# Eight-slot staging ring for the first four parts of the modulation weights, with a second SBUF buffer and recounted arrival semaphores

A Trainium2 kernel in raw Bass, reviewed for correctness before it was run.

## The reference

~~~python
import jax
import jax.numpy as jnp
from jax import lax
import numpy as np
D_MODEL = 2048
BATCH = 1
SEQ = 256
DEPTH = 1
CHUNK = 64
D_MIX = D_MODEL
N_GROUPS = 4
GROUP_W = D_MIX // N_GROUPS
HEAD_DIM = 64
A_HEADS = GROUP_W // HEAD_DIM
A_HEAD_DIM = HEAD_DIM
A_LORA_W = 64
A_LORA_A = 64
A_LORA_G = 128
A_GN_EPS = A_HEAD_DIM * 1e-5
B_HEADS = GROUP_W // HEAD_DIM
B_HEAD_DIM = HEAD_DIM
IDX_HEADS = 4
IDX_DIM = 64
TOPK_MAX = 256
Q_BLOCK = 128
C_HEADS = GROUP_W // HEAD_DIM
C_HEAD_DIM = HEAD_DIM
LEFT_CHUNKS = 8
REL_CLIP = 256
D_HEADS = GROUP_W // HEAD_DIM
D_KEY_DIM = HEAD_DIM // 2
D_VAL_DIM = HEAD_DIM
RET_GN_EPS = 1e-5
D_FF = 256 * ((8 * D_MODEL // 3 + 255) // 256)
CONV_W = 3
LN_EPS = 1e-5
DEEPNORM_ALPHA = (2 * DEPTH) ** 0.25
DEEPNORM_BETA = (8 * DEPTH) ** -0.25
A_SPLITS = (GROUP_W, GROUP_W, GROUP_W, A_LORA_W, A_LORA_A, A_LORA_G)
B_SPLITS = (GROUP_W, B_HEAD_DIM, B_HEAD_DIM, IDX_HEADS * IDX_DIM, IDX_DIM, IDX_HEADS)
C_SPLITS = (GROUP_W, GROUP_W, GROUP_W)
D_SPLITS = (D_HEADS * D_KEY_DIM, D_HEADS * D_KEY_DIM, GROUP_W, GROUP_W)
A_COLS = sum(A_SPLITS)
B_COLS = sum(B_SPLITS)
C_COLS = sum(C_SPLITS)
D_COLS = sum(D_SPLITS)
N_IN = A_COLS + B_COLS + C_COLS + D_COLS
kernel_name = 'hybrid_stream_encoder'
F32 = jnp.float32
def _split(x, sizes):
    return jnp.split(x, np.cumsum(sizes)[:-1].tolist(), axis=-1)
def _layer_norm(x, g, b):
    xf = x.astype(F32)
    mu = jnp.mean(xf, -1, keepdims=True)
    var = jnp.mean(jnp.square(xf - mu), -1, keepdims=True)
    return ((xf - mu) * lax.rsqrt(var + LN_EPS)).astype(x.dtype) * g + b
def _norm_last(y, eps):
    yf = y.astype(F32)
    mu = jnp.mean(yf, -1, keepdims=True)
    var = jnp.mean(jnp.square(yf - mu), -1, keepdims=True)
    return (yf - mu) * lax.rsqrt(var + eps)
def _shift_right(x):
    return jnp.pad(x, ((0, 0), (1, 0), (0, 0)))[:, :-1]
def _alibi_slopes(n):
    return 2.0 ** (-8.0 * jnp.arange(1, n + 1, dtype=F32) / n)
def _rwkv7_mix(p, mu, w0, w2, a0, a2, g2, k_k, k_a, r_k, ln_g, ln_b):
    bsz, t_len, _ = p.shape
    p = p + (_shift_right(p) - p) * mu
    r, k, v, wl, al, gl = _split(p, A_SPLITS)
    w_log = -jax.nn.softplus(-(w0 + jnp.tanh(wl) @ w2)) - 0.5
    decay = jnp.exp(-jnp.exp(w_log.astype(F32)))
    a = jax.nn.sigmoid(a0 + al @ a2)
    g = jax.nn.sigmoid(gl) @ g2
    hs = lambda z: z.reshape(bsz, t_len, A_HEADS, A_HEAD_DIM)
    kk = hs(k * k_k).astype(F32)
    kk = kk / jnp.maximum(jnp.sqrt(jnp.sum(kk * kk, -1, keepdims=True)), 1e-12)
    k = k * (1.0 + (a - 1.0) * k_a)
    r_h, k_h, v_h, a_h = hs(r), hs(k), hs(v), hs(a)
    seq = tuple(jnp.moveaxis(z.astype(F32), 1, 0) for z in
                (r_h, hs(decay), k_h, v_h, -kk, kk * a_h))
    def step(state, inp):
        r_t, w_t, k_t, v_t, a_t, b_t = inp
        sa = jnp.einsum('bhvk,bhk->bhv', state, a_t)
        state = (state * w_t[:, :, None, :] + sa[..., None] * b_t[:, :, None, :]
                 + v_t[..., None] * k_t[:, :, None, :])
        return state, jnp.einsum('bhvk,bhk->bhv', state, r_t)
    s0 = jnp.zeros((bsz, A_HEADS, A_HEAD_DIM, A_HEAD_DIM), F32)
    _, y = lax.scan(step, s0, seq)
    y = jnp.moveaxis(y, 0, 1)
    y = _norm_last(y, A_GN_EPS).reshape(bsz, t_len, GROUP_W) * ln_g + ln_b
    bonus = jnp.sum(r_h * k_h * r_k, -1, keepdims=True) * v_h
    return (y + bonus.reshape(bsz, t_len, GROUP_W)) * g
def _dsa_mix(q, k, v, qi, ki, wi):
    bsz, t_len, _ = q.shape
    topk = min(TOPK_MAX, t_len // 4)
    nb = t_len // Q_BLOCK
    q = jnp.moveaxis(q.reshape(bsz, nb, Q_BLOCK, B_HEADS, B_HEAD_DIM), 1, 0)
    qi = jnp.moveaxis(qi.reshape(bsz, nb, Q_BLOCK, IDX_HEADS, IDX_DIM), 1, 0)
    wi = jnp.moveaxis(wi.reshape(bsz, nb, Q_BLOCK, IDX_HEADS), 1, 0) * (IDX_HEADS ** -0.5)
    key_pos = jnp.arange(t_len)
    slopes = _alibi_slopes(B_HEADS)
    gather = jax.vmap(lambda table, idx: table[idx])
    def block(args):
        n, qb, qib, wib = args
        t = n * Q_BLOCK + jnp.arange(Q_BLOCK)
        limit = (t // CHUNK + 1) * CHUNK
        logits = jnp.einsum('bqhd,bsd->bqhs', qib, ki) * (IDX_DIM ** -0.5)
        score = jnp.einsum('bqhs,bqh->bqs', jax.nn.relu(logits), wib).astype(F32)
        score = jnp.where(key_pos[None, None, :] < limit[None, :, None], score, -jnp.inf)
        _, idx = lax.top_k(score, topk)
        sel_ok = idx < limit[None, :, None]
        k_sel = gather(k, idx)
        v_sel = gather(v, idx)
        s = jnp.einsum('bqhd,bqkd->bqhk', qb, k_sel).astype(F32) * (B_HEAD_DIM ** -0.5)
        dist = jnp.abs(t[None, :, None] - idx).astype(F32)
        s = s - slopes[None, None, :, None] * dist[:, :, None, :]
        s = jnp.where(sel_ok[:, :, None, :], s, -jnp.inf)
        pr = jax.nn.softmax(s, axis=-1).astype(v.dtype)
        return jnp.einsum('bqhk,bqkd->bqhd', pr, v_sel)
    out = lax.map(block, (jnp.arange(nb), q, qi, wi))
    return jnp.moveaxis(out, 0, 1).reshape(bsz, t_len, GROUP_W)
def _chunk_attn_mix(q, k, v, rel_bias):
    bsz, t_len, _ = q.shape
    nc = t_len // CHUNK
    band = (LEFT_CHUNKS + 1) * CHUNK
    pad = LEFT_CHUNKS * CHUNK
    q = jnp.moveaxis(q.reshape(bsz, nc, CHUNK, C_HEADS, C_HEAD_DIM), 1, 0)
    kp = jnp.pad(k.reshape(bsz, t_len, C_HEADS, C_HEAD_DIM), ((0, 0), (pad, 0), (0, 0), (0, 0)))
    vp = jnp.pad(v.reshape(bsz, t_len, C_HEADS, C_HEAD_DIM), ((0, 0), (pad, 0), (0, 0), (0, 0)))
    i = jnp.arange(CHUNK)[:, None]
    j = jnp.arange(band)[None, :]
    rel = jnp.clip(i - j + pad, -REL_CLIP, REL_CLIP) + REL_CLIP
    bias = rel_bias[:, rel].astype(F32)
    def chunk(args):
        n, qc = args
        kc = lax.dynamic_slice_in_dim(kp, n * CHUNK, band, axis=1)
        vc = lax.dynamic_slice_in_dim(vp, n * CHUNK, band, axis=1)
        s = jnp.einsum('bqhd,bkhd->bhqk', qc, kc).astype(F32) * (C_HEAD_DIM ** -0.5) + bias[None]
        ok = j >= pad - n * CHUNK
        s = jnp.where(ok[None, None], s, -jnp.inf)
        pr = jax.nn.softmax(s, axis=-1).astype(vc.dtype)
        return jnp.einsum('bhqk,bkhd->bqhd', pr, vc)
    out = lax.map(chunk, (jnp.arange(nc), q))
    return jnp.moveaxis(out, 0, 1).reshape(bsz, t_len, GROUP_W)
def _retention_mix(q, k, v, g):
    bsz, t_len, _ = q.shape
    nc = t_len // CHUNK
    q = q.reshape(bsz, nc, CHUNK, D_HEADS, D_KEY_DIM)
    k = k.reshape(bsz, nc, CHUNK, D_HEADS, D_KEY_DIM) * (D_KEY_DIM ** -0.5)
    v = v.reshape(bsz, nc, CHUNK, D_HEADS, D_VAL_DIM)
    log_gamma = jnp.log1p(-(2.0 ** (-5.0 - jnp.arange(D_HEADS, dtype=F32))))
    pos = jnp.arange(CHUNK, dtype=F32)
    diff = pos[:, None] - pos[None, :]
    intra_decay = jnp.where(diff >= 0, jnp.exp(log_gamma[:, None, None] * jnp.maximum(diff, 0.0)), 0.0)
    kv_decay = jnp.exp(log_gamma[:, None] * (CHUNK - 1 - pos)[None, :])
    q_decay = jnp.exp(log_gamma[:, None] * (pos + 1)[None, :])
    chunk_decay = jnp.exp(log_gamma * CHUNK)
    s = jnp.einsum('bnihd,bnjhd->bnhij', q, k).astype(F32) * intra_decay
    intra = jnp.einsum('bnhij,bnjhe->bnihe', s, v.astype(F32))
    kv = jnp.einsum('bnjhd,bnjhe,hj->nbhde', k.astype(F32), v.astype(F32), kv_decay)
    def step(state, kv_n):
        return state * chunk_decay[None, :, None, None] + kv_n, state
    r0 = jnp.zeros((bsz, D_HEADS, D_KEY_DIM, D_VAL_DIM), F32)
    _, r_prev = lax.scan(step, r0, kv)
    inter = jnp.einsum('bnihd,hi,nbhde->bnihe', q.astype(F32), q_decay, r_prev)
    y = _norm_last(intra + inter, RET_GN_EPS).reshape(bsz, t_len, GROUP_W)
    return y * jax.nn.silu(g)
def _causal_dwconv(x, w, b):
    out = lax.conv_general_dilated(
        x, w[:, None, :].astype(x.dtype), window_strides=(1,),
        padding=((CONV_W - 1, 0),), dimension_numbers=('NWC', 'WIO', 'NWC'),
        feature_group_count=x.shape[-1])
    return out + b
def setup_inputs(seed: int = 0) -> dict:
    key = jax.random.key(seed)
    ks = iter(jax.random.split(key, 32))
    nrm = lambda shape, scale: jax.random.normal(next(ks), shape, F32) * scale
    L = DEPTH
    return {
        'x': nrm((BATCH, SEQ, D_MODEL), 1.0),
        'c': nrm((BATCH, D_MODEL), 1.0),
        'w_mod': nrm((L, D_MODEL, 6 * D_MODEL), 0.2 * D_MODEL ** -0.5),
        'b_mod': nrm((L, 6 * D_MODEL), 0.01),
        'w_in': nrm((L, D_MODEL, N_IN), D_MODEL ** -0.5),
        'rwkv_mu': jax.random.uniform(next(ks), (L, A_COLS), F32),
        'rwkv_w0': jax.random.uniform(next(ks), (L, GROUP_W), F32, -6.0, 1.0),
        'rwkv_w2': nrm((L, A_LORA_W, GROUP_W), 0.1 * A_LORA_W ** -0.5),
        'rwkv_a0': nrm((L, GROUP_W), 0.1),
        'rwkv_a2': nrm((L, A_LORA_A, GROUP_W), 0.1 * A_LORA_A ** -0.5),
        'rwkv_g2': nrm((L, A_LORA_G, GROUP_W), A_LORA_G ** -0.5),
        'rwkv_kk': 0.85 + nrm((L, GROUP_W), 0.05),
        'rwkv_ka': 1.0 + nrm((L, GROUP_W), 0.05),
        'rwkv_rk': nrm((L, A_HEADS, A_HEAD_DIM), 0.1),
        'rwkv_ln_g': 1.0 + nrm((L, GROUP_W), 0.02),
        'rwkv_ln_b': nrm((L, GROUP_W), 0.02),
        'chunk_rel_bias': nrm((L, C_HEADS, 2 * REL_CLIP + 1), 0.1),
        'w_out': nrm((L, D_MIX, D_MODEL), DEEPNORM_BETA * D_MIX ** -0.5),
        'ln1_g': 1.0 + nrm((L, D_MODEL), 0.02),
        'ln1_b': nrm((L, D_MODEL), 0.02),
        'w_up': nrm((L, D_MODEL, 2 * D_FF), D_MODEL ** -0.5),
        'conv_w': nrm((L, CONV_W, D_FF), CONV_W ** -0.5),
        'conv_b': nrm((L, D_FF), 0.02),
        'w_down': nrm((L, D_FF, D_MODEL), DEEPNORM_BETA * D_FF ** -0.5),
        'ln2_g': 1.0 + nrm((L, D_MODEL), 0.02),
        'ln2_b': nrm((L, D_MODEL), 0.02),
    }
def reference(x, c, w_mod, b_mod, w_in, rwkv_mu, rwkv_w0, rwkv_w2, rwkv_a0, rwkv_a2,
              rwkv_g2, rwkv_kk, rwkv_ka, rwkv_rk, rwkv_ln_g, rwkv_ln_b, chunk_rel_bias,
              w_out, ln1_g, ln1_b, w_up, conv_w, conv_b, w_down, ln2_g, ln2_b):
    c_act = jax.nn.silu(c)
    for l in range(DEPTH):
        mod = c_act @ w_mod[l] + b_mod[l]
        sh1, sc1, gt1, sh2, sc2, gt2 = [m[:, None, :] for m in jnp.split(mod, 6, axis=-1)]
        h = x * (1.0 + sc1) + sh1
        proj = h @ w_in[l]
        p_a, p_b, p_c, p_d = _split(proj, (A_COLS, B_COLS, C_COLS, D_COLS))
        y_a = _rwkv7_mix(p_a, rwkv_mu[l], rwkv_w0[l], rwkv_w2[l], rwkv_a0[l], rwkv_a2[l],
                         rwkv_g2[l], rwkv_kk[l], rwkv_ka[l], rwkv_rk[l], rwkv_ln_g[l], rwkv_ln_b[l])
        qb, kb, vb, qib, kib, wib = _split(p_b, B_SPLITS)
        y_b = _dsa_mix(qb, kb, vb, qib, kib, wib)
        qc, kc, vc = _split(p_c, C_SPLITS)
        y_c = _chunk_attn_mix(qc, kc, vc, chunk_rel_bias[l])
        qd, kd, vd, gd = _split(p_d, D_SPLITS)
        y_d = _retention_mix(qd, kd, vd, gd)
        mix = jnp.concatenate([y_a, y_b, y_c, y_d], axis=-1) @ w_out[l]
        x = _layer_norm(DEEPNORM_ALPHA * x + (1.0 + gt1) * mix, ln1_g[l], ln1_b[l])
        h = x * (1.0 + sc2) + sh2
        gate, up = _split(h @ w_up[l], (D_FF, D_FF))
        f = jax.nn.silu(_causal_dwconv(gate, conv_w[l], conv_b[l])) * up
        x = _layer_norm(DEEPNORM_ALPHA * x + (1.0 + gt2) * (f @ w_down[l]), ln2_g[l], ln2_b[l])
    return x
_drawn_inputs = setup_inputs
def setup_inputs(seed=0):
    import zlib
    import numpy as np
    out = dict(_drawn_inputs(seed))
    spreads = {}
    factors = {'b_mod': 3.5,
     'rwkv_w2': 8.0,
     'rwkv_a0': 8.0,
     'rwkv_a2': 8.0,
     'rwkv_kk': 8.0,
     'rwkv_ka': 7.767,
     'rwkv_ln_g': 25.128,
     'rwkv_ln_b': 26.469,
     'chunk_rel_bias': 41.836,
     'ln1_g': 2.714,
     'ln1_b': 2.771,
     'conv_b': 8.0,
     'ln2_g': 22.997,
     'ln2_b': 22.07}
    for name, (base, spread) in spreads.items():
        noise = np.random.default_rng([zlib.crc32(name.encode()), seed]).standard_normal(out[name].shape)
        drawn = base * np.exp(spread * noise) if base else spread * noise
        out[name] = jnp.asarray(drawn.astype(out[name].dtype))
    for name, factor in factors.items():
        out[name] = (out[name] * factor).astype(out[name].dtype)
    return out
~~~

## The kernel before

This version passed the check below.

Parts that the change does not touch are left out, as marked.

~~~python
import concourse.bass as bass
from concourse import mybir
from contextlib import ExitStack
D, T, P = 2048, 256, 128
KT = D // P
CHUNK, HD = 64, 64
GW = 512
HEADS = GW // HD
D_FF = 256 * ((8 * D // 3 + 255) // 256)
FT = D_FF // P
A_COLS, B_COLS, C_COLS, D_COLS = 3 * GW + 256, GW + 2 * HD + 4 * 64 + 64 + 4, 3 * GW, 2 * 256 + 2 * GW
B0, C0, D0 = A_COLS, A_COLS + B_COLS, A_COLS + B_COLS + C_COLS
ALPHA = 2.0 ** 0.25
KAPPA = 0.6065306597126334
BIG = 1.0e30
TAKEN = -3.0e38
LN_EPS, A_EPS, RET_EPS = 1e-5, HD * 1e-5, 1e-5
TOPK = T // 4
RING = 4
AHEAD = 3
N_IN_BLOCKS, N_OUT_BLOCKS, N_UP, N_DOWN_BLOCKS = 12, 4, D_FF // 512, 4
CH_IN = KT // 2
CH_DOWN = FT // 2
N0_OUT = N_IN_BLOCKS * CH_IN
N0_UP = N0_OUT + N_OUT_BLOCKS * CH_IN
N0_DOWN = N0_UP + 2 * N_UP * CH_IN
N_ALL = N0_DOWN + N_DOWN_BLOCKS * CH_DOWN
MOD_W = 1024
MOD_PARTS = 6 * D // MOD_W
MODS_IN = (MOD_PARTS - 2) * KT
UP_MODS = 4
SH1, SC1, GT1, SH2, SC2, GT2 = (16 * i for i in range(6))
CF = dict(ident=0, ones=128, heads2=256, flip=384, decay=512)
CF_W = 512 + 1024
N_EVAC_IN = [4, 4, 4, 1, 2, 2, 2, 2, 2, 2, 2, 2]
LEVELS = 6
CB = dict(ident=0, level=128, level0t=128 + 7 * 128, su=128 + 8 * 128, iu=128 + 9 * 128,
          ret=128 + 10 * 128, slope=128 + 13 * 128, dist=128 + 21 * 128, band=128 + 24 * 128)
CB_W = 128 + 27 * 128
PR = dict(mu=0, w0=14, a0=18, kk=22, ka=26, rk=30, conv_b=34, conv2=34 + FT,
          conv0=128, conv1=128 + FT, ln1_g=128 + 2 * FT, ln1_b=128 + 2 * FT + 16)
RW = ["turn", "gram"] + [f"{s}{l}" for l in range(1, LEVELS + 1) for s in ("ld", "dx")] + \
     ["gram2", "rhs0", "sa0", "state", "rhs1", "sa1", "y1"]
RW_ACT = ["turned"] + [f"dt{l}" for l in range(2, LEVELS + 1)] + ["rhs0", "sa0", "y0", "rhs1", "sa1", "y1"]
RW_DVE = ["ar", "inv0"] + [f"{s}{l}" for l in range(1, LEVELS + 1) for s in ("x", "d")] + ["gf", "state"]
UNITS = HEADS // 2
GROUPS = 4
GROUP_CHUNKS = 7
FIRST_CHUNKS = (GROUPS - 1) * GROUP_CHUNKS
MODS_BESIDE_H = 2
K_BLOCK, R_BLOCK, V_BLOCK, QI_BLOCK, LORA = 0, 1, 2, 3, "lora"
A_TILES = {K_BLOCK: 4, LORA: 12, R_BLOCK: 0, V_BLOCK: 8}
def chunk_at(n):
    g, i = divmod(n, GROUP_CHUNKS)
    if g < GROUPS:
        b = [K_BLOCK, K_BLOCK, LORA, R_BLOCK, R_BLOCK, V_BLOCK, V_BLOCK][i]
        return (b, 4 * g, 4) if b == LORA else (b, 4 * g + 2 * (i in (1, 4, 6)), 2)
    if n < 4 * CH_IN:
        return QI_BLOCK, 4 * (n - GROUPS * GROUP_CHUNKS), 4
    b, j = divmod(n, CH_IN)
    return b, 2 * j, 2
DONE_IN = {23: K_BLOCK, 24: LORA, 26: R_BLOCK, 28: V_BLOCK, 32: QI_BLOCK} | \
          {CH_IN * (b + 1): b for b in range(4, N_IN_BLOCKS)}
DONE_AT = {b: n for n, b in DONE_IN.items()}
MIXED = {K_BLOCK: 0, LORA: 4, R_BLOCK: 6, V_BLOCK: 10}
EARLY = [11, 15]
SETUP = {(23, 1): "squares", (24, 1): "norms", (25, 0): "inverse 0", (25, 1): "inverse 1", (26, 1): "inverse 2",
         (27, 1): "inverse 3", (29, 1): "lora", (30, 1): "cumulate", (31, 1): "hats"}
RW_FROM = 33
RW_TO = RW_FROM + UNITS * len(RW) // 2
AT_FROM = RW_TO + 2
MIX = [("indexer", i) for i in range(4)] + [("attention", i) for i in range(2 * (HEADS + 2))] + \
      [("retention", i) for i in range(5)] + [("norm", i) for i in range(2)]
FINISH = ["sa0", "state", "rhs1", "y1"]
# ... lines 75 to 87 left out
    if n < RW_FROM:
        return int(n >= FIRST_CHUNKS and (half == 1 or n >= GROUPS * GROUP_CHUNKS))
    if n < RW_TO:
        u, stage = rw_stage(n, half)
        spare = u == 0 and stage in FINISH or u == UNITS - 1 and stage in ("rhs0", "sa1")
        return 2 if stage == "gram" else int(stage in ("turn", "gram2") or stage.startswith("dx") or spare)
    return (2 if (n, half) == (AT_FROM + 1, 0) else 1) if AT_FROM <= n < AT_FROM + 15 else 0
def mod_turns():
    turns, part, q = {}, 4, 4 * KT + MODS_BESIDE_H
    for k in range(2 * N_IN_BLOCKS * CH_IN):
        stage = (k - 2 * RW_FROM) % len(RW)
        free = k < 2 * (RW_FROM - 5) or (3 <= stage <= 12 if k < 2 * RW_TO else k < 2 * AT_FROM + 4)
        if part <= 7 and q >= (part + 1) * KT and free:
            turns[divmod(k, 2)] = part
            part += 1
        q += mods_at(*divmod(k, 2))
    assert part == 8 and q == MODS_IN, (part, q)
    return turns
def step(names, name, u):
    return u * len(names) + names.index(name) + 1
def encoder_layer(nc, x, c, w_mod, b_mod, w_in, rwkv_mu, rwkv_w0, rwkv_w2, rwkv_a0, rwkv_a2, rwkv_g2,
                  rwkv_kk, rwkv_ka, rwkv_rk, rwkv_ln_g, rwkv_ln_b, chunk_rel_bias, w_out, ln1_g, ln1_b,
                  w_up, conv_w, conv_b, w_down, ln2_g, ln2_b, const_f, const_b, out):
    f32, f32r, bf16 = mybir.dt.float32, mybir.dt.float32r, mybir.dt.bfloat16
    ALU, ACT, AX = mybir.AluOpType, mybir.ActivationFunctionType, mybir.AxisListType
    ds = bass.ds
    base = (nc.sbuf_base + 63) // 64 * 64
    def sb(name, shape, off_kb, dt=f32):
        return nc.alloc_sbuf_tensor_at(name, shape, dt, offset=base + int(off_kb * 1024))
    RAW = sb("RAW", [P, RING, 2, 512], 0)
    WHI = sb("WHI", [P, RING, 2, 512], 16, f32r)
    WLO = sb("WLO", [P, RING, 2, 512], 32, f32r)
    HHI = sb("HHI", [P, KT, T], 48, f32r)
    HLO = sb("HLO", [P, KT, T], 64, f32r)
    LN2G, LN2B = sb("LN2G", [P, D], 48), sb("LN2B", [P, D], 56)
    GB2, DGM2, ZT2 = sb("GB2", [P, D], 64), sb("DGM2", [P, 4, 512], 168), sb("ZT2", [P, 512], 76)
    FHI = sb("FHI", [P, FT, T], 80, f32r)
    FLO = sb("FLO", [P, FT, T], 80 + FT, f32r)
    MODR = sb("MODR", [P, RING, MOD_W], 80)
    ACC = sb("ACC", [P, 2, MOD_W], 96)
    PA = sb("PA", [P, 14, T], 104)
    DQK, DV, DG = sb("DQK", [P, 4, T], 104), sb("DV", [P, 2, GW], 108), sb("DG", [P, 2, GW], 112)
    BQ, BK = sb("BQ", [P, 4, T], 118), sb("BK", [P, 2, T], 122)
    BQI, BVW = sb("BQI", [P, 2, T], 124), sb("BVW", [P, 2, 68], 126)
    CQ, CK, CV = sb("CQ", [P, 4, T], 127), sb("CK", [P, 4, T], 131), sb("CV", [P, 2, GW], 135)
    W2A2, G2 = sb("W2A2", [P, GW], 139), sb("G2", [P, GW], 141)
    LNAG, LNAB = sb("LNAG", [P, GW], 147), sb("LNAB", [P, GW], 173)
    AL = sb("AL", [P, UNITS, T], 143)
    EM, SIG = sb("EM", [P, 2, P], 149), sb("SIG", [P, UNITS, T], 168.25)
    KKN, TA = sb("KKN", [P, T], 150), sb("TA", [P, T], 151)
    CU, EP = sb("CU", [P, 2, 129], 152), sb("EP", [P, 2, 129], 153.0625)
    LT, DI, DT = sb("LT", [P, 4, P], 154.25), sb("DI", [P, 4, P], 156.25), sb("DT", [P, 4, P], 158.25)
    XI, ET = sb("XI", [P, 4, P], 160.25), sb("ET", [P, 4, P], 162.25)
    GTR, FTR = sb("GTR", [P, 4, P], 154.25), sb("FTR", [P, 4, P], 156.25)
    VTA = sb("VTA", [P, 2, GW], 164.25)
    YSU, YSQ = sb("YSU", [P, 2, P], 175), sb("YSQ", [P, 2, GW], 168.25)
    MST = sb("MST", [P, HD], 172.5)
    TB, RK = sb("TB", [P, 2, 2, P], 180), sb("RK", [P, T], 182)
    RH, SA = sb("RH", [P, P], 183), sb("SA", [P, P], 183.5)
    AR, BH, KH = sb("AR", [P, 2, 2, P], 184), sb("BH", [P, T], 186), sb("KH", [P, T], 187)
    RN, SQ = sb("RN", [P, 4, T], 188), sb("SQ", [P, 4, T], 154.25)
    PB, PTB = sb("PB", [P, 2, 384], 147), sb("PTB", [P, 2, 384], 150)
    SC, RL, SEL = sb("SC", [P, 384], 153), sb("RL", [P, 2, T], 154.5), sb("SEL", [P, 384], 156.5, bf16)
    STD, BIA = sb("STD", [P, 2, 384], 157.25), sb("BIA", [P, HEADS, T], 160.25)
    X0, X1 = sb("X0", [P, 2, D], 176), sb("X1", [P, 2, D], 176)
    YG = [sb(f"Y{g}", [P, 2, GW], 176 + 4 * i) for i, g in enumerate("ABCD")]
    YA, YD = YG[0], YG[3]
    XT, HTMP = sb("XT", [P, KT, T], 120), sb("HTMP", [P, 4, T], 172)
    XR, GB1 = sb("XR", [P, 2, D], 104), sb("GB1", [P, D], 120)
    DGM1, ZT1 = sb("DGM1", [P, 4, 512], 128), sb("ZT1", [P, 512], 136)
    LN1G, LN1B = sb("LN1G", [P, D], 80), sb("LN1B", [P, D], 88)
    ACC2, MODR2 = sb("ACC2", [P, 2, MOD_W], 160), sb("MODR2", [P, RING, MOD_W], 144)
    CFT = sb("CFT", [P, CF_W], 192)
    PCOL, BMC, MC = sb("PCOL", [P, 256], 198), sb("BMC", [P, 96], 199), sb("MC", [P, 96], 199.5)
    SM = sb("SM", [P, 224], 199.875)
    CBT = sb("CBT", [P, CB_W], 200.75, bf16)
    PROW = sb("PROW", [P, 3, P], 172)
    GF, SF = sb("GF", [P, 4, T], 194), sb("SF", [P, 4, T], 201)
    def cf(name, n=128):
        return CFT[:, CF[name]:CF[name] + n]
    def cb(name, n=128, i=0):
        return CBT[:, CB[name] + i * 128:CB[name] + i * 128 + n]
    def pc(name, i=0):
        return PCOL[:, PR[name] + i:PR[name] + i + 1]
    def bc(ap, shape):
        return ap.unsqueeze(len(shape) - 1).broadcast_to(shape)
    IDENT, ONES, HEADS2, FLIP = cf("ident"), cf("ones"), cf("heads2"), cf("flip")
    IDB = cb("ident")
    OMU, CC = SM[:, 0:14], SM[:, 16:32]
    KMID, NKMID, IMID = SM[:, 32:34], SM[:, 34:36], SM[:, 36:38]
    BON = SM[:, 40:56]
    NM, SUM, REC = SM[:, 56:72], SM[:, 72:104], SM[:, 104:120]
    S1, S2, RS = SM[:, 120:136], SM[:, 136:152], SM[:, 152:168]
    W4, T8, CSG, EPS = SM[:, 168:176], SM[:, 176:184], SM[:, 184:200], SM[:, 200:203]
    CCOL, CC4 = SM[:, 204:220], SM[:, 184:188]
    BST, MV = SM[:, 56:104], SM[:, 104:112]
    SCG, SHB, CONV = SM[:, 120:136], SM[:, 136:152], SM[:, 152:168]
    with ExitStack() as ctx:
        def sem(name):
            return ctx.enter_context(nc.semaphore(name))
        G = [ctx.enter_context(nc.psum_tensor(f"G{i}", [P, 512], f32)) for i in range(4)]
        M = [ctx.enter_context(nc.psum_tensor(f"M{i}", [P, 512], f32)) for i in range(4)]
        raw_in = [sem(f"raw_in{i}") for i in range(RING)]
        mod_in = [sem(f"mod_in{i}") for i in range(RING)]
        hi_done, lo_done = sem("hi_done"), sem("lo_done")
        w_used = sem("w_used")
        evac = [sem("evac_even"), sem("evac_odd")]
        mod_done, mod_sum, mod_col = sem("mod_done"), sem("mod_sum"), sem("mod_col")
        c_in, cf_in, x_in, prow_in = sem("c_in"), sem("cf_in"), sem("x_in"), sem("prow_in")
        late_in, lnp_in, ln2_in, bias_in = sem("late_in"), sem("lnp_in"), sem("ln2_in"), sem("bias_in")
        pcol_pe, pcol_done, silu_c = sem("pcol_pe"), sem("pcol_done"), sem("silu_c")
        xt_pe, xt_act = sem("xt_pe"), sem("xt_act")
        h_new, h_hi, h_lo = sem("h_new"), sem("h_hi"), sem("h_lo")
        mixed, gates = sem("mixed"), sem("gates")
        kn_sq, kn_pe, kn_sqrt = sem("kn_sq"), sem("kn_pe"), sem("kn_sqrt")
        rw_pe, rw_act, rw_dve = sem("rw_pe"), sem("rw_act"), sem("rw_dve")
        lora_pe, prep_dve, prep_act = sem("lora_pe"), sem("prep_dve"), sem("prep_act")
        lnab_in = sem("lnab_in")
        centred, squared, var_sum, std_done = sem("centred"), sem("squared"), sem("var_sum"), sem("std_done")
        a_gate, a_done = sem("a_gate"), sem("a_done")
        ix_pe, ix_act, ix_dve, sel_done = sem("ix_pe"), sem("ix_act"), sem("ix_dve"), sem("sel_done")
        at_s, at_max, at_exp, at_turn, at_pt, at_pv, at_y = (sem("at_" + n) for n in
                                                            ("s", "max", "exp", "turn", "pt", "pv", "y"))
        ret_s, ret_m, ret_pv, ret_y, d_done = (sem("ret_" + n) for n in ("s", "m", "pv", "y", "done"))
        y_pe, y_hi, y_lo = sem("y_pe"), sem("y_hi"), sem("y_lo")
        gb_dve, gb_pe, gb_act = sem("gb_dve"), sem("gb_pe"), sem("gb_act")
        ln_var, ln_std, zn_done, zn_pe = sem("ln_var"), sem("ln_std"), sem("zn_done"), sem("zn_pe")
        x1_done = sem("x1_done")
        conv_cp, g_pre, g_sig = sem("conv_cp"), sem("g_pre"), sem("g_sig")
        f_hi, f_lo = sem("f_hi"), sem("f_lo")
        out_ready, out_sent, scaled = [sem("out_ready0"), sem("out_ready1")], sem("out_sent"), sem("scaled")
        dve_own, zeroed, evac_lora, rw_flip = sem("dve_own"), sem("zeroed"), sem("evac_lora"), sem("rw_flip")
        EV = []
        for b in range(N_IN_BLOCKS):
            EV.append(N_EVAC_IN[b] + (EV[b - 2] if b >= 2 else 0))
        EV0 = EV[-2:]
        EV1 = [EV0[0] + 4, EV0[1] + 4]
        EV2 = [EV1[0] + 4 * N_UP, EV1[1] + 2 * N_UP]
        def raw_count(n):
            double = sum(1 for m in range(n % RING, n + 1, RING) if m // CH_IN == 5)
            return 16 * (n // RING + 1 + double)
        RAW_SHIFT = raw_count(N0_OUT) - 16 * (N0_OUT // RING + 1)
        def pair(b):
            if b == V_BLOCK:
                return M[0], M[1]
            return (M[2],) if b == LORA else (G[2 * (b % 2)], G[2 * (b % 2) + 1])
        def out_pair(b):
            return G[2 * (b % 2)], G[2 * (b % 2) + 1]
        def wide(w, s):
            return w[:, s, :, :].rearrange("p k n -> p (k n)").rearrange("p (k n) -> p k n", k=4)
        def dup_views(dst, s):
            d, r = dst[:, s, :, :], RAW[:, s, :, :]
            two = lambda lo: r[:, :, lo:lo + 64].unsqueeze(2).broadcast_to((P, 2, 2, 64))
            return [(d[:, :, 0:128].rearrange("p k (a n) -> p k a n", a=2), two(0)),
                    (d[:, :, 128:256].rearrange("p k (a n) -> p k a n", a=2), two(128)),
                    (d[:, :, 256:320], r[:, :, 64:128]), (d[:, :, 320:324], r[:, :, 192:196])]
        block = ctx.enter_context(nc.Block())
        @block.sync
        def _(sp):
            sp.dma_start(CCOL, c.rearrange("a (p t) -> (a p) t", t=KT)).then_inc(c_in, 16)
            sp.dma_start(CFT[:, :], const_f).then_inc(cf_in, 16)
            xv = x.rearrange("a (t p) d -> (a p) t d", p=P)
            for t in range(2):
                sp.dma_start(X0[:, t, :], xv[:, t, :]).then_inc(x_in, 16)
            r128 = lambda ap: ap.rearrange("a (j p) -> (a j) p", p=P)
            cw = lambda i: conv_w[0, i, :].rearrange("(j p) -> j p", p=P)
            for g, name, src, n in [
                    (0, "mu", r128(rwkv_mu), 14), (0, "w0", r128(rwkv_w0), 4), (0, "a0", r128(rwkv_a0), 4),
                    (0, "kk", r128(rwkv_kk), 4), (0, "ka", r128(rwkv_ka), 4),
                    (0, "rk", rwkv_rk.rearrange("a (j h) d -> (a j) (h d)", h=2), 4),
                    (0, "conv_b", r128(conv_b), FT), (0, "conv2", cw(2), FT), (1, "conv0", cw(0), FT),
                    (1, "conv1", cw(1), FT), (1, "ln1_g", r128(ln1_g), KT), (1, "ln1_b", r128(ln1_b), KT)]:
                r = PR[name] - 128 * g
                sp.dma_start(PROW[r:r + n, g, :], src).then_inc(prow_in, 16)
            sp.dma_start(PROW[0:96, 2, :], r128(b_mod)).then_inc(prow_in, 16)
            wi, wo, wu, wd = (w[0].rearrange("(t p) n -> p t n", p=P) for w in (w_in, w_out, w_up, w_down))
            bkv, bqi = B0 + GW, B0 + GW + 2 * HD
            cols = {K_BLOCK: [(GW, GW)], LORA: [(3 * GW, 256)], R_BLOCK: [(0, GW)], V_BLOCK: [(2 * GW, GW)],
                    QI_BLOCK: [(bqi, 256)], 4: [(B0, GW)], 5: [(bkv, 128), (bqi + 256, 68)], 6: [(C0, GW)],
                    7: [(C0 + GW, GW)], 8: [(C0 + 2 * GW, GW)], 9: [(D0, GW)], 10: [(D0 + GW, GW)],
                    11: [(D0 + 2 * GW, GW)]}
# ... lines 269 to 272 left out
            for n in range(N0_OUT):
                b, kt, kts = chunk_at(n)
                if n == 0:
                    sp.wait_ge(mod_done, 10)
                if n == FIRST_CHUNKS + 3:
                    sp.dma_start(CBT[:, :], const_b.bitcast(bf16)).then_inc(late_in, 16)
# ... lines 279 to 293 left out
                if n == AT_FROM + AHEAD:
                    load_bias()
            with sp.Fori(0, N_OUT_BLOCKS) as b:
                for j in range(CH_IN):
                    sp.wait_ge(lo_done, b * CH_IN + (N0_OUT + j - RING + 1))
                    sp.dma_start(RAW[:, j % RING, :, :], wo[:, 2 * j:2 * j + 2, ds(b * 512, 512)])\
                      .then_inc(raw_in[j % RING], 16)
            with sp.Fori(0, N_UP) as i:
                for j in range(2 * CH_IN):
                    half, jj = divmod(j, CH_IN)
                    sp.wait_ge(lo_done, i * (2 * CH_IN) + (N0_UP + j - RING + 1))
                    sp.dma_start(RAW[:, j % RING, :, :],
                                 wu[:, 2 * jj:2 * jj + 2, ds(i * 512 + half * D_FF, 512)])\
                      .then_inc(raw_in[j % RING], 16)
            for b in range(N_DOWN_BLOCKS):
                for j in range(CH_DOWN):
                    n = N0_DOWN + b * CH_DOWN + j
                    sp.wait_ge(lo_done, n - RING + 1)
                    sp.dma_start(RAW[:, n % RING, :, :], wd[:, 2 * j:2 * j + 2, b * 512:(b + 1) * 512])\
                      .then_inc(raw_in[n % RING], 16)
                if b == 0:
                    sp.wait_ge(w_used, N0_DOWN)
                    sp.dma_start(LN2G[:, :], ln2_g[0, :].partition_broadcast(P)).then_inc(ln2_in, 16)
                    sp.dma_start(LN2B[:, :], ln2_b[0, :].partition_broadcast(P)).then_inc(ln2_in, 16)
            ov = out.rearrange("a (t p) d -> (a p) t d", p=P)
            for n in range(4):
                t, cols = 1 - n // 2, slice(n % 2 * (D // 2), (n % 2 + 1) * (D // 2))
                sp.wait_ge(out_ready[t], n % 2 + 1)
                sp.dma_start(ov[:, t, cols], X1[:, t, cols]).then_inc(out_sent, 16)
            sp.wait_ge(out_sent, 64)
        @block.gpsimd
        def _(pool):
            pool.memset(CU[:, :, 0:1], 0.0).then_inc(zeroed, 1)
            pool.memset(EPS[:, 0:1], LN_EPS).then_inc(zeroed, 1)
            wm = w_mod[0].rearrange("(p t) n -> p t n", t=KT)
            wm6 = w_mod[0].rearrange("(p t) (s n) -> p t s n", t=KT, s=6)
            for q in range(4 * KT):
                m, t = divmod(q, KT)
                if q >= RING:
                    pool.wait_ge(mod_done, q - RING + 1)
                pool.dma_start(MODR[:, t % RING, :].rearrange("p (s n) -> p s n", s=2),
                               wm6[:, t, 0:2, m * 512:(m + 1) * 512]).then_inc(mod_in[t % RING], 16)
            def parts(first, last):
                with pool.Fori(first, last) as m:
                    for t in range(KT):
                        pool.wait_ge(mod_done, m * KT + (t - RING + 1))
                        pool.dma_start(MODR[:, t % RING, :], wm[:, t, ds(m * MOD_W, MOD_W)])\
                            .then_inc(mod_in[t % RING], 16)
            parts(4, MOD_PARTS - 2)
            pool.wait_ge(d_done, 1)
            pool.wait_ge(mod_done, MODS_IN)
            pool.memset(ACC2[:, :, :], 0.0).then_inc(zeroed, 1)
            xv = x.rearrange("a (t p) d -> (a p) t d", p=P)
            for t in range(2):
                pool.dma_start(XR[:, t, :], xv[:, t, :]).then_inc(lnp_in, 16)
            pool.dma_start(LN1G[:, :], ln1_g[0, :].partition_broadcast(P)).then_inc(lnp_in, 16)
            pool.dma_start(LN1B[:, :], ln1_b[0, :].partition_broadcast(P)).then_inc(lnp_in, 16)
            def last_parts(i, ks):
                for k in ks:
                    pool.wait_ge(mod_done, i * 8 + (MODS_IN + k - RING + 1))
                    row, m = i * 4 + k // 2, MOD_PARTS - 2 + k % 2
                    pool.dma_start(MODR2[:, k % RING:k % RING + 1, :], wm[:, ds(row, 1), m * MOD_W:(m + 1) * MOD_W])\
                        .then_inc(mod_in[k % RING], 16)
            last_parts(0, range(RING))
            pool.wait_ge(zn_pe, 8)
            pool.wait_ge(zn_done, 4)
            pool.wait_ge(h_lo, 2 * KT)
            for c0 in range(0, D, 512):
                for t in range(2):
                    pool.tensor_tensor(X1[:, t, c0:c0 + 512], X1[:, t, c0:c0 + 512], LN1G[:, c0:c0 + 512], ALU.mult)\
                        .then_inc(x1_done, 1)
            for n, c0 in enumerate(range(0, D, 512)):
                for t in range(2):
                    pool.wait_ge(x1_done, 2 * n + t + 1)
                    pool.tensor_tensor(X1[:, t, c0:c0 + 512], X1[:, t, c0:c0 + 512], LN1B[:, c0:c0 + 512], ALU.add)\
                        .then_inc(x1_done, 1)
            last_parts(0, range(RING, 8))
            with pool.Fori(1, UP_MODS) as i:
                last_parts(i, range(8))
            for n in range(2):
                cols = slice(n * (D // 2), (n + 1) * (D // 2))
                pool.wait_ge(scaled, n + 1)
                pool.tensor_tensor(X1[:, 1, cols], X1[:, 1, cols], LN2B[:, cols], ALU.add).then_inc(out_ready[1], 1)
        @block.scalar
        def _(act):
# ... lines 379 to 616 left out
                up_block(i)
            for n in range(N0_DOWN, N_ALL):
                split_hi(n + AHEAD)
                if n == N0_DOWN:
                    act.wait_ge(gb_pe, 8)
                    act.wait_ge(w_used, N0_DOWN)
                    for nb in range(4):
                        act.activation(GB2[:, nb * 512:(nb + 1) * 512], M[nb][:, :], ACT.Copy).then_inc(gb_act, 1)
            for t in range(2):
                act.wait_ge(ln_var, 3 + t)
                act.activation(MV[:, 4 * t + 2:4 * t + 3], MV[:, 4 * t + 1:4 * t + 2], ACT.Sqrt,
                               bias=EPS[:, 0:1]).then_inc(ln_std, 1)
        @block.vector
        def _(dve):
            own = [0, None]
            def mark(ins):
                own[0] += 1
                return ins.then_inc(dve_own, 1)
            def settle():
                dve.wait_ge(dve_own, own[0] if own[1] is None else own[1] + own[0])
            def split_lo(n):
                if n >= N_ALL:
                    return
                s = n % RING
                dve.wait_ge(hi_done, n + 1)
                if n // CH_IN == 5:
                    for (dst, src), (h, _) in zip(dup_views(WLO, s), dup_views(WHI, s)):
                        ins = dve.tensor_tensor(dst, src, h.bitcast(f32), ALU.subtract)
                    ins.then_inc(lo_done, 1)
                else:
                    dve.tensor_tensor(WLO[:, s, :, :], RAW[:, s, :, :], WHI[:, s, :, :].bitcast(f32),
                                          ALU.subtract).then_inc(lo_done, 1)
            def split_lo_at(s, n):
                dve.wait_ge(hi_done, n + 1)
                dve.tensor_tensor(WLO[:, s, :, :], RAW[:, s, :, :], WHI[:, s, :, :].bitcast(f32),
                                  ALU.subtract).then_inc(lo_done, 1)
            def mod_add(m, t):
                q = m * KT + t
                dve.wait_ge(mod_in[t % RING], 16 * (q // RING + 1))
                a, w, ck = ACC[:, m % 2, :], MODR[:, t % RING, :], CC[:, t:t + 1]
                if t == 0:
                    if m >= 2:
                        dve.wait_ge(mod_sum, m - 1)
                    ins = dve.tensor_scalar(a, w, ck, None, ALU.mult)
                else:
                    dve.wait_ge(mod_done, q)
                    ins = dve.scalar_tensor_tensor(a, w, ck, a, ALU.mult, ALU.add)
                ins.then_inc(mod_done, 1)
            def mod_cols(m):
                dve.wait_ge(mod_sum, m + 1)
                if m < GROUPS:
                    two = lambda a: a[:, 0:32].rearrange("p (s k) -> p s k", s=2)[:, :, 4 * m:4 * m + 4]
                    dve.tensor_tensor(two(MC), M[3][:, 0:8].rearrange("p (s k) -> p s k", s=2), two(BMC), ALU.add)\
                       .then_inc(mod_col, 1)
                    return
                at = slice(8 * m, 8 * m + 8)
                dve.tensor_tensor(MC[:, at], M[3][:, 0:8], BMC[:, at], ALU.add)\
                   .then_inc(mod_col, 1)
            dve.wait_ge(silu_c, 1)
            dve.wait_ge(c_in, 16)
            mark(dve.tensor_tensor(CC, CCOL, CSG, ALU.mult))
            settle()
            for t in range(KT):
                mod_add(0, t)
            dve.wait_ge(pcol_done, 3)
            mark(dve.tensor_scalar(OMU, PCOL[:, 0:14], -1.0, 1.0, ALU.mult, ALU.add))
            mark(dve.tensor_scalar(BMC[:, SC1:SH2], BMC[:, SC1:SH2], 1.0, None, ALU.add))
            mark(dve.tensor_scalar(BMC[:, SC2:96], BMC[:, SC2:96], 1.0, None, ALU.add))
            settle()
            def h_split(kt, done):
                dve.wait_ge(h_hi, done + kt + 1)
                dve.tensor_tensor(HLO[:, kt, :], HTMP[:, kt % 4, :], HHI[:, kt, :].bitcast(f32), ALU.subtract)\
                   .then_inc(h_lo, 1)
            dve.wait_ge(xt_act, 8)
            def h_new_tile(kt):
                if kt >= 4:
                    dve.wait_ge(h_lo, kt - 3)
                dve.tensor_scalar(HTMP[:, kt % 4, :], XT[:, kt, :], MC[:, SC1 + kt:SC1 + kt + 1],
# ... lines 695 to 1036 left out
            dve.wait_ge(evac[1], EV1[1])
            for t in range(2):
                layer_stats(t)
            two_parts(SC2)
            dve.wait_ge(mod_col, MOD_PARTS - 2)
            mark(dve.tensor_tensor(SCG, PCOL[:, PR["ln1_g"]:PR["ln1_g"] + KT], MC[:, SC2:SC2 + KT], ALU.mult))
            mark(dve.tensor_tensor(SHB, PCOL[:, PR["ln1_b"]:PR["ln1_b"] + KT], MC[:, SC2:SC2 + KT], ALU.mult))
            settle()
            mark(dve.tensor_tensor(SHB, SHB, MC[:, SH2:SH2 + KT], ALU.add))
            for t in range(2):
                dve.wait_ge(ln_std, t + 1)
                mark(dve.reciprocal(MV[:, 4 * t + 3:4 * t + 4], MV[:, 4 * t + 2:4 * t + 3]))
            settle()
            for half in range(2):
                for t in range(2):
                    normalise(t, slice(half * D // 2, (half + 1) * D // 2)).then_inc(zn_done, 1)
            for kt in range(KT):
                if kt % 2 == 0:
                    dve.wait_ge(zn_pe, kt // 2 + 1)
                if kt >= 4:
                    dve.wait_ge(h_lo, KT + kt - 3)
                dve.tensor_scalar(HTMP[:, kt % 4, :], M[kt // 2 % 4][:, (kt % 2) * T:(kt % 2) * T + T],
                                  SCG[:, kt:kt + 1], SHB[:, kt:kt + 1], ALU.mult, ALU.add).then_inc(h_new, 1)
                if kt >= 2:
                    h_split(kt - 2, KT)
                if kt in EARLY:
                    split_lo(N0_UP + AHEAD + EARLY.index(kt))
            h_split(KT - 2, KT)
            h_split(KT - 1, KT)
            OWN_UP = 5
            n_own = own[0]
            def up_block(i, mods, early=0):
                own[0], own[1] = n_own, i * OWN_UP
                for j in range(2 * CH_IN):
                    if j >= early:
                        split_lo_at((j + AHEAD) % RING, i * (2 * CH_IN) + (N0_UP + j + AHEAD))
                    if mods and j % 2:
                        k = j // 2
                        dve.wait_ge(mod_in[k % RING], i * 32 + (16 * MODS_IN // RING + 16 * (k // RING + 1) - 32))
                        dve.wait_ge(conv_cp, i + 1)
                        dve.wait_ge(mod_done, i * 8 + (MODS_IN + k - 9))
                        a = ACC2[:, k % 2, :]
                        dve.scalar_tensor_tensor(a, MODR2[:, k % RING, :], CC4[:, k // 2:k // 2 + 1], a,
                                                 ALU.mult, ALU.add).then_inc(mod_done, 1)
                    if j == 0:
                        if mods:
                            dve.wait_ge(mod_done, i * 8 + (MODS_IN - 8))
                            dve.tensor_copy(CC4, CC[:, ds(i * 4 - 4, 4)])
                        dve.wait_ge(evac[0], i * 4 + EV1[0])
                        for k, name in enumerate(("conv_b", "conv2", "conv1", "conv0")):
                            ins = dve.tensor_copy(CONV[:, 4 * k:4 * k + 4], PCOL[:, ds(i * 4 + PR[name], 4)])
                        ins.then_inc(conv_cp, 1)
                    if j == CH_IN - 1:
                        dve.wait_ge(conv_cp, i + 1)
                        for k in range(4):
                            g = G[k // 2][:, (k % 2) * T:(k % 2) * T + T]
                            dve.wait_ge(g_pre, i * 4 + (2 * (k // 2) + 2))
                            mark(dve.scalar_tensor_tensor(GF[:, k, 1:T], g[:, 0:T - 1], CONV[:, 8 + k:9 + k],
                                                          GF[:, k, 1:T], ALU.mult, ALU.add))
                        settle()
                        for k in range(4):
                            g = G[k // 2][:, (k % 2) * T:(k % 2) * T + T]
                            dve.scalar_tensor_tensor(GF[:, k, 2:T], g[:, 0:T - 2], CONV[:, 12 + k:13 + k],
                                                     GF[:, k, 2:T], ALU.mult, ALU.add).then_inc(evac[0], 1)
                    if j == 2 * CH_IN - 1:
                        dve.wait_ge(evac[0], i * 4 + (EV1[0] + 4))
                        dve.wait_ge(g_sig, i + 1)
                        gf, sf = GF[:, :, :].rearrange("p k n -> p (k n)"), SF[:, :, :].rearrange("p k n -> p (k n)")
                        mark(dve.tensor_tensor(gf, gf, sf, ALU.mult))
                        settle()
                        dve.wait_ge(w_used, i * (2 * CH_IN) + (N0_UP + 2 * CH_IN))
                        for k in range(2):
                            dve.tensor_tensor(gf[:, 512 * k:512 * k + 512], G[2 + k][:, :],
                                              gf[:, 512 * k:512 * k + 512], ALU.mult).then_inc(evac[1], 1)
                        dve.wait_ge(evac[1], i * 2 + (EV1[1] + 2))
                        dve.wait_ge(f_hi, i + 1)
                        dve.tensor_tensor(FLO[:, ds(i * 4, 4), :], GF[:, :, :], FHI[:, ds(i * 4, 4), :].bitcast(f32),
# ... lines 1114 to 1167 left out
        def _(pe):
# ... lines 1169 to 1178 left out
            def tm(s, kk, kt, banks, start, stop, ahi=None, alo=None):
# ... lines 1180 to 1185 left out
                return ins
            def mod_reduce(m, acc=ACC, at=0):
                for q in range(8):
                    ins = mm(M[3][:, at + q:at + q + 1], acc[:, m % 2, q * P:(q + 1) * P], ONES[:, 0:1],
# ... lines 1190 to 1203 left out
            def first_parts(ms):
                for m in ms:
                    pe.wait_ge(mod_done, (m + 1) * KT)
                    if m:
                        pe.wait_ge(mod_col, m)
# ... lines 1209 to 1439 left out
            for n in range(N0_OUT):
                if n <= FIRST_CHUNKS and n % GROUP_CHUNKS == 0:
                    first_parts((n // GROUP_CHUNKS,))
                for half in range(2):
                    w_in_half(n, half)
                    if (n, half) in turns:
                        m = turns[n, half]
                        if n >= RW_TO:
                            pe.wait_ge(rw_act, UNITS * len(RW_ACT))
                        pe.wait_ge(mod_done, (m + 1) * KT)
                        pe.wait_ge(mod_col, m)
                        mod_reduce(m)
# ... lines 1452 to 1502 left out
            for b in range(1, N_OUT_BLOCKS):
                w_out_chunks(b, range(CH_IN))
            pe.wait_ge(mod_done, MODS_IN)
            pe.wait_ge(gb_act, 4)
            for m in (8, 9):
# ... lines 1508 to 1529 left out
            with pe.Fori(1, UP_MODS + 2) as i:
                up_block(i)
            pe.wait_ge(mod_done, MOD_PARTS * KT)
            for m in (MOD_PARTS - 2, MOD_PARTS - 1):
                mod_reduce(m, ACC2, 8 * (m % 2))
# ... lines 1535 to 1552 left out
_INS = ['x', 'c', 'w_mod', 'b_mod', 'w_in', 'rwkv_mu', 'rwkv_w0', 'rwkv_w2', 'rwkv_a0', 'rwkv_a2', 'rwkv_g2',
# ... lines 1554 to 1588 left out
def kernel(**inputs):
# ... lines 1590 to 1596 left out
    for name, a in [(n, inputs[n]) for n in _INS] + [("const_f", const_f), ("const_b", const_b)]:
        a = _np.ascontiguousarray(a)
        arrays[f"in_{name}_dram"] = a
        args.append(nc.dram_tensor(f"in_{name}_dram", a.shape, _mybir.dt.from_np(a.dtype), kind="ExternalInput").ap())
    args.append(nc.dram_tensor("out_0_dram", (1, T, D), _mybir.dt.float32, kind="ExternalOutput").ap())
# ... lines 1602 to 1605 left out
~~~

## The change

The first 64 tiles of `w_mod` gate the start of the layer, so the change lets eight of their loads be in flight instead of four. Four slots stay in `MODR`, and four more are placed in `MODA`, in SBUF space meant for tensors of later phases. `mod_slot` gives each load its slot, buffer and arrival count. From part 4 on the ring is four deep again, and `MOD_LAPS` carries the new count into the up-projection loop.

~~~diff
--- before.py
+++ after.py
@@ -17,8 +17,9 @@
 LN_EPS, A_EPS, RET_EPS = 1e-5, HD * 1e-5, 1e-5
 TOPK = T // 4
 RING = 4
 AHEAD = 3
+FIRST_RING = 8
 N_IN_BLOCKS, N_OUT_BLOCKS, N_UP, N_DOWN_BLOCKS = 12, 4, D_FF // 512, 4
 CH_IN = KT // 2
 CH_DOWN = FT // 2
 N0_OUT = N_IN_BLOCKS * CH_IN
@@ -27,8 +28,9 @@
 N_ALL = N0_DOWN + N_DOWN_BLOCKS * CH_DOWN
 MOD_W = 1024
 MOD_PARTS = 6 * D // MOD_W
 MODS_IN = (MOD_PARTS - 2) * KT
+MOD_LAPS = 4 * KT // FIRST_RING + (MODS_IN - 4 * KT) // RING
 UP_MODS = 4
 SH1, SC1, GT1, SH2, SC2, GT2 = (16 * i for i in range(6))
 CF = dict(ident=0, ones=128, heads2=256, flip=384, decay=512)
 CF_W = 512 + 1024
@@ -122,9 +124,9 @@
     LN2G, LN2B = sb("LN2G", [P, D], 48), sb("LN2B", [P, D], 56)
     GB2, DGM2, ZT2 = sb("GB2", [P, D], 64), sb("DGM2", [P, 4, 512], 168), sb("ZT2", [P, 512], 76)
     FHI = sb("FHI", [P, FT, T], 80, f32r)
     FLO = sb("FLO", [P, FT, T], 80 + FT, f32r)
-    MODR = sb("MODR", [P, RING, MOD_W], 80)
+    MODR, MODA = sb("MODR", [P, RING, MOD_W], 80), sb("MODA", [P, FIRST_RING - RING, MOD_W], 156.25)
     ACC = sb("ACC", [P, 2, MOD_W], 96)
     PA = sb("PA", [P, 14, T], 104)
     DQK, DV, DG = sb("DQK", [P, 4, T], 104), sb("DV", [P, 2, GW], 108), sb("DG", [P, 2, GW], 112)
     BQ, BK = sb("BQ", [P, 4, T], 118), sb("BK", [P, 2, T], 122)
@@ -187,9 +189,9 @@
             return ctx.enter_context(nc.semaphore(name))
         G = [ctx.enter_context(nc.psum_tensor(f"G{i}", [P, 512], f32)) for i in range(4)]
         M = [ctx.enter_context(nc.psum_tensor(f"M{i}", [P, 512], f32)) for i in range(4)]
         raw_in = [sem(f"raw_in{i}") for i in range(RING)]
-        mod_in = [sem(f"mod_in{i}") for i in range(RING)]
+        mod_in = [sem(f"mod_in{i}") for i in range(FIRST_RING)]
         hi_done, lo_done = sem("hi_done"), sem("lo_done")
         w_used = sem("w_used")
         evac = [sem("evac_even"), sem("evac_odd")]
         mod_done, mod_sum, mod_col = sem("mod_done"), sem("mod_sum"), sem("mod_col")
@@ -226,8 +228,14 @@
         def raw_count(n):
             double = sum(1 for m in range(n % RING, n + 1, RING) if m // CH_IN == 5)
             return 16 * (n // RING + 1 + double)
         RAW_SHIFT = raw_count(N0_OUT) - 16 * (N0_OUT // RING + 1)
+        def mod_slot(q):
+            if q < 4 * KT:
+                s, lap = q % FIRST_RING, q // FIRST_RING
+            else:
+                s, lap = q % RING, 4 * KT // FIRST_RING + (q - 4 * KT) // RING
+            return s, (MODR[:, s, :] if s < RING else MODA[:, s - RING, :]), 16 * (lap + 1)
         def pair(b):
             if b == V_BLOCK:
                 return M[0], M[1]
             return (M[2],) if b == LORA else (G[2 * (b % 2)], G[2 * (b % 2) + 1])
@@ -328,12 +336,13 @@
             wm = w_mod[0].rearrange("(p t) n -> p t n", t=KT)
             wm6 = w_mod[0].rearrange("(p t) (s n) -> p t s n", t=KT, s=6)
             for q in range(4 * KT):
                 m, t = divmod(q, KT)
-                if q >= RING:
-                    pool.wait_ge(mod_done, q - RING + 1)
-                pool.dma_start(MODR[:, t % RING, :].rearrange("p (s n) -> p s n", s=2),
-                               wm6[:, t, 0:2, m * 512:(m + 1) * 512]).then_inc(mod_in[t % RING], 16)
+                if q >= FIRST_RING:
+                    pool.wait_ge(mod_done, q - FIRST_RING + 1)
+                s, buf, _ = mod_slot(q)
+                pool.dma_start(buf.rearrange("p (s n) -> p s n", s=2),
+                               wm6[:, t, 0:2, m * 512:(m + 1) * 512]).then_inc(mod_in[s], 16)
             def parts(first, last):
                 with pool.Fori(first, last) as m:
                     for t in range(KT):
                         pool.wait_ge(mod_done, m * KT + (t - RING + 1))
@@ -651,10 +660,11 @@
                 dve.tensor_tensor(WLO[:, s, :, :], RAW[:, s, :, :], WHI[:, s, :, :].bitcast(f32),
                                   ALU.subtract).then_inc(lo_done, 1)
             def mod_add(m, t):
                 q = m * KT + t
-                dve.wait_ge(mod_in[t % RING], 16 * (q // RING + 1))
-                a, w, ck = ACC[:, m % 2, :], MODR[:, t % RING, :], CC[:, t:t + 1]
+                s, w, landed = mod_slot(q)
+                dve.wait_ge(mod_in[s], landed)
+                a, ck = ACC[:, m % 2, :], CC[:, t:t + 1]
                 if t == 0:
                     if m >= 2:
                         dve.wait_ge(mod_sum, m - 1)
                     ins = dve.tensor_scalar(a, w, ck, None, ALU.mult)
@@ -1071,9 +1081,9 @@
                     if j >= early:
                         split_lo_at((j + AHEAD) % RING, i * (2 * CH_IN) + (N0_UP + j + AHEAD))
                     if mods and j % 2:
                         k = j // 2
-                        dve.wait_ge(mod_in[k % RING], i * 32 + (16 * MODS_IN // RING + 16 * (k // RING + 1) - 32))
+                        dve.wait_ge(mod_in[k % RING], i * 32 + (16 * MOD_LAPS + 16 * (k // RING + 1) - 32))
                         dve.wait_ge(conv_cp, i + 1)
                         dve.wait_ge(mod_done, i * 8 + (MODS_IN + k - 9))
                         a = ACC2[:, k % 2, :]
                         dve.scalar_tensor_tensor(a, MODR2[:, k % RING, :], CC4[:, k // 2:k // 2 + 1], a,
~~~

## The check

The check is the build for the chip, then a run in the instruction-level simulator with its race detector on. The run must end, and the outputs must be finite and agree with the reference within bounds. The ways it can end:

A. it passes
B. a data race: two accesses to the same memory (SBUF, PSUM or DRAM) that nothing orders, a PSUM bank conflict among them
C. a semaphore race: a wait that different increments can meet, or an increment or clear that is not ordered with a wait and can change what the wait sees
D. deadlock or hang: instructions wait on each other for ever, whether the build finds the cycle, the simulator stops, or the run times out
E. NaN or inf turns up in an output or on the way
F. wrong values: finite, but they differ from the reference by more than the check allows
G. a read of memory that was never written or still holds another tile's data, or an access out of bounds
H. the build refuses the kernel: no space, an operand or instruction that the hardware rules do not allow, or a check of the builder such as low-precision accumulation
I. the chip stops the program with an error

## The review, before the run

**Slot and semaphore counts**

- The first phase has 64 loads over 8 slots, so each `mod_in[0..7]` gets 8 laps and reaches 128. `mod_slot` returns `16 * (q // 8 + 1)`, which matches.
- Parts 4 to 9 have 96 loads over 4 slots, which is 24 laps. `lap = 8 + (q - 64) // 4` matches `parts`, which still increments `mod_in[t % RING]`.
- `MOD_LAPS = 64 // 8 + 96 // 4 = 32`, so slots 0 to 3 stand at 512. At i=1, k=0 the up loop waits for 32 + 512 + 16 - 32 = 528, which is correct. The old base of 640 would have hung.
- Slots 4 to 7 are never waited on after q=63.

**Reuse of a slot**

- Load q waits for `mod_done >= q - 7`, so add q-8 has finished and the slot is free.
- At the handover, q=64 waits for `mod_done >= 61`. Its slot 0 was last read by q=56, and slots 1 to 3 by 57 to 59. This is safe.
- At most one load per slot semaphore is in flight, so no wait can be met by another load's increments.
- The loads cannot deadlock. The first eight need no wait, and later ones wait only on earlier adds.
- Four more semaphores stay below the 256 on the core, of which some are reserved. The view `buf.rearrange("p (s n) -> p s n", s=2)` gives the same [128, 2, 512] as before.

**Placement of `MODA`, the place that deserves the least trust**

`MODA` is `[P, 4, 1024]` in fp32, 16 KiB per partition, at 156.25 KiB. It covers bytes 160000 to 176384, that is 156.25 to 172.25 KiB.

- `SQ`, `DI`, `DT`, `XI`, `ET`, `VTA` and `SIG` lie in or partly in this range. `SQ` is used from setup step (23, 1). PE passes `first_parts((3,))` at n=21, which waits for `mod_done >= 64`, so this setup work comes after the last `MODA` read. `STD`, `SEL`, `BIA`, `ACC2` and `FLO` come later still.
- `SIG` and `YSQ` also end at 172.25, but two early tensors begin at 172: `PROW` (172 to 173.5) and `HTMP` (172 to 176). Byte 172 * 1024 is 176128, so the last 256 bytes of `MODA` slot 3 are `PROW[:, 0, 0:64]` and `HTMP[:, 0, 0:64]`.

`PROW`: SP fills it at the start with `sp.dma_start(PROW[r:r + n, g, :], src).then_inc(prow_in, 16)`. The group 0 rows take `mu`, `w0` and the rest, and SP waits on nothing beforehand. Pool issues q=7 into `MODA[:, 3, :]` on all partitions, also without a wait because 7 < `FIRST_RING`. Two DMAs from two queues write the same bytes and no semaphore joins them. The Trainium skill's page "DMA: Bandwidth & Descriptors" says only a completion semaphore orders DMAs.

The loser is damaged in either order. Either `PCOL` partitions 0 to 63 receive modulation weights, or columns 960 to 1023 of tile q=7 (sc1 columns 448 to 511) receive parameters.

`HTMP`: `h_new_tile(kt)` writes `HTMP[:, kt % 4, :]` for kt = 0, 4, 8, 12, with h made group by group from parts 0 to 3. Loads q = 15, 23, ..., 63 use the same slot 3. Load q=23 is issued once `mod_done >= 16`, which is when part 0 has been summed and kt=0 is about to be written. Its only guard is `pool.wait_ge(mod_done, q - FIRST_RING + 1)`, which says nothing about the h split. The `HTMP` waits on `h_lo` say nothing about `mod_in[7]`.

The old `MODR` at 80 to 96 had no such neighbour. The allocations are explicit offsets with deliberate overlaps, so the build should not object. The race detector should report the `PROW`/`MODA` pair at the start, before any output is compared. On a chip the result could be wrong values.

**Numerics**: the order of the adds and the dtypes are unchanged.

Chances: A 4%, B 86%, C 2%, D 1%, E 1%, F 4%, G 1%, H 1%, I 0%.

Forecast: B

## The result

The version failed with a data race.

~~~text
RaceCondition: Single-core race (core 0)
WRITE(MODA_62) without proper synchronization with prior op WRITE(PROW_135) that updates prow_in to 16, but this WRITE only waited on prow_in >= 0. Both are SDMA packets (numbered per (queue, engine) ring, over the whole run, in the order their producers registered them): prior is packets on HWDGE queue of SP (qSPDynamicHW) engines 0,1,2,3,4,5,6,7,8,9,10,11,12,13 (#4 on engine 0); current is packets on SWDGE queue 0 (qPoolDynamic) engines 0,1,2,3,4,5,6,7,8,9,10,11,12,13,14,15 (#7 on engine 0): different DMA queues, and nothing but a waited semaphore orders packets across queues. Remedy: wait t [cut]
Prior Instruction I-145 :  SP DMACopy out=[dt.float32@PROW_135_set:[[384, 14], [1, 128]]] in=[dt.float32@in_rwkv_mu_dram_set:[[128, 14], [1, 128]]] queue=qSPDynamicHW mode=Copy oob_is_err=True cce_op=AluOpType.bypass single_packet=False ant_dge_precooked=True  update:S[prow_in]+=16
Current Instruction I-773 :  PL DMACopy out=[dt.float32@MODA_62_set+3072:[[4096, 128], [512, 2], [1, 512]]] in=[dt.float32@in_w_mod_dram_set+86016:[[196608, 128], [2048, 2], [1, 512]]] queue=qPoolDynamic mode=Copy oob_is_err=True cce_op=AluOpType.bypass single_packet=False ant_dge_precooked=False  update:S[mod_in7]+=16
~~~

## The repair

A later version passed the same check. Against the failing version:

~~~diff
--- before.py
+++ after.py
@@ -119,19 +119,19 @@
     RAW = sb("RAW", [P, RING, 2, 512], 0)
     WHI = sb("WHI", [P, RING, 2, 512], 16, f32r)
     WLO = sb("WLO", [P, RING, 2, 512], 32, f32r)
     HHI = sb("HHI", [P, KT, T], 48, f32r)
     HLO = sb("HLO", [P, KT, T], 64, f32r)
     LN2G, LN2B = sb("LN2G", [P, D], 48), sb("LN2B", [P, D], 56)
     GB2, DGM2, ZT2 = sb("GB2", [P, D], 64), sb("DGM2", [P, 4, 512], 168), sb("ZT2", [P, 512], 76)
     FHI = sb("FHI", [P, FT, T], 80, f32r)
     FLO = sb("FLO", [P, FT, T], 80 + FT, f32r)
-    MODR, MODA = sb("MODR", [P, RING, MOD_W], 80), sb("MODA", [P, FIRST_RING - RING, MOD_W], 156.25)
+    MODR, MODA = sb("MODR", [P, RING, MOD_W], 80), sb("MODA", [P, FIRST_RING - RING, MOD_W], 156)
     ACC = sb("ACC", [P, 2, MOD_W], 96)
     PA = sb("PA", [P, 14, T], 104)
     DQK, DV, DG = sb("DQK", [P, 4, T], 104), sb("DV", [P, 2, GW], 108), sb("DG", [P, 2, GW], 112)
     BQ, BK = sb("BQ", [P, 4, T], 118), sb("BK", [P, 2, T], 122)
     BQI, BVW = sb("BQI", [P, 2, T], 124), sb("BVW", [P, 2, 68], 126)
     CQ, CK, CV = sb("CQ", [P, 4, T], 127), sb("CK", [P, 4, T], 131), sb("CV", [P, 2, GW], 135)
     W2A2, G2 = sb("W2A2", [P, GW], 139), sb("G2", [P, GW], 141)
     LNAG, LNAB = sb("LNAG", [P, GW], 147), sb("LNAB", [P, GW], 173)
     AL = sb("AL", [P, UNITS, T], 143)
~~~

## Why

**The fault.** `MODA` is a `[P, 4, 1024]` fp32 tensor, so it takes 16 KiB per partition. The line `sb("MODA", [P, FIRST_RING - RING, MOD_W], 156.25)` therefore ends it at 172.25 KiB. `PROW` and `HTMP` both start at 172. All three go through `sb`, which adds the same `base`, so the last 256 bytes of `MODA` per partition are also `PROW[:, 0, 0:64]` and `HTMP[:, 0, 0:64]`.

**How the message comes about.** SP starts with loads of `c`, `const_f` and `x`, then the parameter rows, each with `.then_inc(prow_in, 16)`. It waits on nothing before them. The first of these is `mu`, 14 rows into group 0. The tool's prior instruction is this one: source `in_rwkv_mu_dram_set`, destination 14 rows of 128.

Pool's loads wait only `if q >= FIRST_RING:`, so the first eight are issued without a wait. The tool's current instruction writes `MODA_62_set+3072`. Since 3072 is 3 * 1024, that is `MODA[:, 3, :]`, which is slot 7. Its source offset is 86016, or 7 * 12288. One row of `w_mod` has 6 * 2048 = 12288 columns, so t = 7 within part 0 and q = 7. The increment of `mod_in7` agrees.

Both DMAs write the first 256 bytes at 172 KiB on the partitions that hold `mu`. Pool has not waited on `prow_in`, hence "only waited on prow_in >= 0". One DMA is on SP's hardware queue and the other on Pool's software queue, so only a waited semaphore could order them.

The version before had no such pair, because `MODR` lies at 80 to 96 KiB.

**The repair.** The one changed line puts `MODA` at 156, so it ends exactly at 172. The shared bytes are gone for `PROW` and for `HTMP`. This cures the fault: no semaphore or wait changes, and the two DMAs stay unordered but now write disjoint memory. The other lines printed in that diff are unchanged context. The slot arithmetic in `mod_slot`, the base `MOD_LAPS` and the Pool waits are also untouched, and they pass in the later run.

The shift gives `MODA` a new quarter KiB, from 156 to 156.25. That is the tail of `LT` and `GTR`, and it also lies inside `SQ`, `RL`, `MODR2` and `FLO`. The printed uses of `MODR2` and `FLO` come later; those of the other four are on lines left out. `SETUP` starts the squares at (23, 1), while `first_parts((3,))` waits for 64 adds at n = 21. The later run passed with this overlap.

**What is not settled.** The run stopped at the first report, so it does not show whether the `HTMP` overlap would also have been reported. The lines that interleave `mod_add` with `h_new_tile` are partly left out. A wait in Pool before q = 7 for the full count of `prow_in`, which all the row loads share, would order the reported pair of writes, but would leave later ordering to prove: `PROW`'s readers against this load, and `HTMP` against the later loads of slot 7. That alternative is not run.

## On a chip

Yes, it could do harm: the Trainium skill's page "DMA: Bandwidth & Descriptors" states that only a waited completion semaphore orders DMAs, so either write could land last. If the later write lands before the earlier one's data has been consumed, parameter values or modulation weights are silently wrong; with lucky timing the result is right. No chip run is shown.

## The review in hindsight

The review named the cause and the letter. The deciding step was to compute the end of `MODA`, 172.25 KiB, and compare it with tensors that start below that address, early ones included (it left out `FTR`, `RL`, `MODR2` and `DGM2`, which overlap too): "Byte 172 * 1024 is 176128". It then noticed that q = 7 is issued without a wait "because 7 < `FIRST_RING`". The tool reported exactly this pair.

One statement goes further than the code supports.

"The loser is damaged in either order" is too strong. If the first write's data has already been read, by the add of q = 7 or by whatever consumes `PROW`, the second write does no harm. The race is certain but the damage depends on timing.

For `HTMP`, the review says the guard on `mod_done` "says nothing about the h split". For q = 23 that holds: the guard asks for 16 adds, and the first `HTMP` write needs `MC` from `mod_cols(0)`, which waits for the sum of part 0. For later loads the wait may cover `HTMP` writes that DVE issued earlier. The interleaving is on lines left out, and no run shows that pair racing.

## What to carry to other kernels

When a buffer is placed by hand at an explicit offset, compute its end in bytes and list every tensor that starts before that end and ends after the buffer's start, not only the tensors whose space it was meant to borrow. For each one, find the wait that separates the two lifetimes, beginning with loads issued at kernel start. Deepening a ring also lets more of the first loads go out with no wait at all, so check what those first slots share memory with. Issue order does not order two DMAs on different queues: make the issue of the later one wait, directly or through other engines, for the full completion count of the earlier one.
